# A change to a kernel

A Trainium2 kernel in Tile. Each change is traced through the code before it is run; then its result is given, and at the end why.

## The inputs

From the reference program:

~~~python
D_MODEL = 1024
BATCH = 1
SEQ = 512
DEPTH = 1
GRID_W = 64
CTX_LEN = 256
HEAD_DIM = 64
N_HEADS = 16
N_KV_HEADS = 4
GROUP = N_HEADS // N_KV_HEADS
ATTN_W = N_HEADS * HEAD_DIM
KV_W = N_KV_HEADS * HEAD_DIM
WINDOW = 128
ATTN_BLOCK = 128
ATTN_SCALE = HEAD_DIM ** -0.5
ROPE_BASE = 10000.0
ROPE_PAIRS = HEAD_DIM // 4
POOL_WINDOWS = (2, 4, 8, 16)
N_POOL_GROUPS = len(POOL_WINDOWS)
POOL_W = D_MODEL
POOL_GROUP_W = POOL_W // N_POOL_GROUPS
IN_W = ATTN_W + 2 * KV_W + POOL_W + 2 * D_MODEL
SPLIT_POINTS = (ATTN_W, ATTN_W + KV_W, ATTN_W + 2 * KV_W,
                ATTN_W + 2 * KV_W + POOL_W, ATTN_W + 2 * KV_W + POOL_W + D_MODEL)
N_EXPERTS = 32
TOP_K = 4
D_FF = D_MODEL
SWIGLU_ALPHA = 1.702
SWIGLU_LIMIT = 7.0
EXPERT_BLOCK = 128
NORM_EPS = 1e-5
NEG_INF = -1e30
kernel_name = 'hybrid_dit_gqa_pool_moe_block'
_drawn_inputs = setup_inputs
def setup_inputs(seed: int = 0) -> dict:
    key = jax.random.key(seed)
    ks = jax.random.split(key, 24)
    def nrm(k, shape, scale):
        return jax.random.normal(k, shape, jnp.float32) * scale
    D = D_MODEL
    return {
        'x': nrm(ks[0], (BATCH, SEQ, D), 1.0),
        'c': nrm(ks[1], (BATCH, D), 1.0),
        'ctx': nrm(ks[2], (BATCH, CTX_LEN, D), 1.0),
        'c_ctx': nrm(ks[3], (D,), 1.0),
        'w_ada': nrm(ks[4], (DEPTH, D, 6 * D), 0.5 * D ** -0.5),
        'b_ada': nrm(ks[5], (DEPTH, 6 * D), 0.02),
        'norm1_g': 1.0 + nrm(ks[6], (DEPTH, D), 0.02),
        'norm2_g': 1.0 + nrm(ks[7], (DEPTH, D), 0.02),
        'w_in': nrm(ks[8], (DEPTH, D, IN_W), D ** -0.5),
        'b_in': nrm(ks[9], (DEPTH, IN_W), 0.02),
        'attn_sink': nrm(ks[10], (DEPTH, N_HEADS), 0.5),
        'w_pool': nrm(ks[11], (DEPTH, N_POOL_GROUPS, POOL_GROUP_W, POOL_GROUP_W), POOL_GROUP_W ** -0.5),
        'pool_scale': 1.0 + nrm(ks[12], (DEPTH, POOL_W), 0.02),
        'w_attn_br': nrm(ks[13], (DEPTH, ATTN_W, D), ATTN_W ** -0.5),
        'w_pool_br': nrm(ks[14], (DEPTH, POOL_W, D), POOL_W ** -0.5),
        'w_out': nrm(ks[15], (DEPTH, D, D), D ** -0.5),
        'w_router': nrm(ks[16], (DEPTH, D, N_EXPERTS), D ** -0.5),
        'b_router': nrm(ks[17], (DEPTH, N_EXPERTS), 0.01),
        'w_gu': nrm(ks[18], (DEPTH, N_EXPERTS, D, 2 * D_FF), D ** -0.5),
        'b_gu': nrm(ks[19], (DEPTH, N_EXPERTS, 2 * D_FF), 0.02),
        'w_down': nrm(ks[20], (DEPTH, N_EXPERTS, D_FF, D), D_FF ** -0.5),
        'b_down': nrm(ks[21], (DEPTH, N_EXPERTS, D), 0.02),
        'final_g': 1.0 + nrm(ks[22], (D,), 0.02),
    }
def setup_inputs(seed=0):
    import zlib
    import numpy as np
    out = dict(_drawn_inputs(seed))
    spreads = {}
    factors = {'ctx': 3.335,
     'norm1_g': 8.0,
     'norm2_g': 19.682,
     'b_in': 6.552,
     'attn_sink': 8.0,
     'pool_scale': 7.963,
     'b_router': 48.84,
     'b_gu': 42.091,
     'b_down': 64.0,
     'final_g': 8.326}
    for name, (base, spread) in spreads.items():
        noise = np.random.default_rng([zlib.crc32(name.encode()), seed]).standard_normal(out[name].shape)
        drawn = base * np.exp(spread * noise) if base else spread * noise
        out[name] = __import__('jax').numpy.asarray(drawn.astype(out[name].dtype))
    for name, factor in factors.items():
        out[name] = (out[name] * factor).astype(out[name].dtype)
    return out
~~~

## The kernel

This version passes the check below. Parts that the changes do not touch are left out, as marked.

~~~python
from functools import partial
from contextlib import ExitStack
import numpy as np
import concourse.bass as bass
import concourse.tile as tile
from concourse import mybir
from concourse._compat import with_exitstack
F32 = mybir.dt.float32
F32R = mybir.dt.float32r
BF = mybir.dt.bfloat16
I32 = mybir.dt.int32
U32 = mybir.dt.uint32
# ... lines 13 to 15 left out
P = 128
D = 1024
L = 512
LC = 256
KT = D // P
NT = L // P
NTC = LC // P
HD = 64
NKV = 4
# ... lines 25 to 27 left out
NE = 32
TOPK = 4
CAP = 96
NBL = -(-L // CAP) - 1
MAXB = L * TOPK // CAP
LIMIT = 7.0
ALPHA = 1.702
# ... lines 35 to 38 left out
OQ, OK, OV, OU, OGA, OGP = 0, 1024, 1280, 1536, 2560, 3584
R_C, R_CC, R_N1, R_PS, R_BIN, R_BADA, R_END = 0, 8, 16, 24, 32, 68, 108
def shape_constants():
    pos = np.arange(L)
# ... lines 43 to 54 left out
    for g, w in enumerate(POOL_W):
        lo = np.clip(pos - w // 2, 0, L)
        hi = np.clip(pos + w // 2, 0, L)
# ... lines 58 to 60 left out
def body(ctx, tc, x, c, cx, c_ctx, w_ada, b_ada, norm1_g, norm2_g, w_in, b_in, attn_sink, w_pool,
# ... lines 62 to 70 left out
    w_gu, b_gu, w_down, b_down = w_gu[0], b_gu[0], w_down[0], b_down[0]
    out = out[0]
    cp = ctx.enter_context(tc.tile_pool(name="cp", bufs=1))
    sp = ctx.enter_context(tc.tile_pool(name="sp", bufs=1))
    wk = ctx.enter_context(tc.tile_pool(name="wk", bufs=1))
    ps = ctx.enter_context(tc.tile_pool(name="ps", bufs=1, space=bass.MemoryType.PSUM))
    dp = ctx.enter_context(tc.tile_pool(name="dp", bufs=1, space=bass.MemoryType.DRAM))
    def slot(i, shape, dt, name):
        return sp.tile(shape, dt, tag=f"s{i}", name=name)
    wac = {"i": 0}
    def wa(shape, dt, name, i=None):
        if i is None:
            i = wac["i"] % 2
            wac["i"] += 1
        return wk.tile(shape, dt, tag=f"wa{i}", bufs=1, name=name)
    def wb(shape, dt, name):
        return wk.tile(shape, dt, tag="wb", bufs=5, name=name)
    def small(shape, dt, name, bufs=4):
        return wk.tile(shape, dt, tag=f"sm_{name}", bufs=bufs, name=name)
    def ps_s(name):
        return ps.tile([P, 1024], F32, tag="S", bufs=2, name=name)
# ... lines 92 to 97 left out
    def split(hi, lo, raw, eng="act"):
# ... lines 99 to 105 left out
    def mm3(o, lh, ll, rh, rl, n, last=True, first=True):
# ... lines 107 to 113 left out
    ident = cp.tile([P, P], F32, name="ident")
    dve.tensor_scalar(ident, jp, 0.0, None, op0=ALU.is_equal)
# ... lines 116 to 135 left out
        raw = slot(RD[ring["r"] % len(RD)], [P, KT, 256], F32, name)
# ... lines 137 to 139 left out
    def hw(shape, dt, name):
        return wk.tile(shape, dt, tag="hw", bufs=4, name=name)
    def halves(raw, m, eng="act"):
        hi = hw([P, KT, P], F32R, "whi")
        lo = hw([P, KT, P], F32R, "wlo")
# ... lines 145 to 160 left out
    bv = wk.tile([1, 256], F32, tag="tv", bufs=1, name="bv")
# ... lines 162 to 167 left out
        act.activation(t, pt, AF.Identity, bias=bcol(off, m), scale=1.0)
# ... lines 169 to 183 left out
    def x_load(i):
        src = x if i < 2 else cx
        r0 = i * 256 if i < 2 else 0
        nc.sync.dma_start(xt[i], src[r0:r0 + 256].rearrange("(t p) n -> p t n", p=P))
    def wada_load(j):
        for part in (1, 0):
            i = (13, 14, 15, "wa", "wa")[(2 * j + 1 - part) % 5]
            raw = wa([P, KT, 256], F32, "wada") if i == "wa" else slot(i, [P, KT, 256], F32, "wada")
            c0 = part * D + j * 256
# ... lines 193 to 203 left out
        raw = wad.pop((j, 1))
# ... lines 205 to 341 left out
    def k_mm(m):
        wh, wl = kw[m]
# ... lines 344 to 378 left out
    def ada_load(q, s_):
        c0 = 2 * D + q * 256
        raw = slot(s_, [P, KT, 256], F32, "wada2")
# ... lines 382 to 394 left out
    def ada_out(q, raw):
        part, cc = divmod(q, 4)
# ... lines 397 to 462 left out
    def b_out1(U):
        U["tv"] = wk.tile([64, L], F32, tag="tv", bufs=1, name="tv")
# ... lines 465 to 483 left out
    post, lazy, due, cnt = [], [], [], [0]
# ... lines 485 to 560 left out
    tiles, srcs = [], []
# ... lines 562 to 566 left out
    for g in range(NKV):
        if g + 1 < NKV:
            c0 = OQ + (g + 1) * 256
            add_pair(w_in[:, c0:c0 + 256], [q_epi(g + 1, m) for m in range(2)])
        for _ in range(2):
            c0 = (OGA, OGP)[gi // KT] + (gi % KT) * P
# ... lines 573 to 578 left out
    def s_split(i, part):
# ... lines 580 to 585 left out
        hi, lo = wsp[i]
        src = raws[r][:, k, m * P:(m + 1) * P]
# ... lines 588 to 594 left out
    def stream():
        for i, (r, m, epi) in enumerate(tiles):
            while wdone.get(i, 0) < 2:
                run_lazy(1)
            hi, lo = wsp.pop(i)
# ... lines 600 to 623 left out
    at = [None] * NKV
    with tc.manual_schedule():
# ... lines 626 to 650 left out
        st = stream()
# ... lines 652 to 654 left out
        for u in range(NU + 2):
            Bp, Bu, A = Bu, A, (unit(u) if u < NU else None)
            g, n = divmod(u, 4)
            if u < NU and n == 0:
                if g + 1 < NKV:
                    qs_[g + 1] = slot(18 + (g + 1) % 2, [P, GRP, L], F32R, "qs")
            for k in range(SL):
                run_post()
                if Bu and Bu["n"] == 0 and k == 3:
                    at[Bu["g"]] = slot(4 + Bu["g"], [P, 2, 2, L], F32R, f"at{Bu['g']}")
                if A and k < GRP:
                    A["S", k] = ps_s("S")
                    att_scores(A["S", k], qs_[g], A["g"], A["n"], k, A["lo"], A["nl"])
# ... lines 668 to 674 left out
                q = ada_at.get(u - 1)
                if k == 5 and q is not None:
# ... lines 677 to 683 left out
                if A and 1 <= k <= GRP:
                    a_exp(A, k - 1, A.pop(("S", k - 1)))
# ... lines 686 to 695 left out
                for d in [d for d in due if d[0] <= cnt[0]]:
                    lazy.append(d[1])
                    due.remove(d)
                if k == 5 and q is not None:
# ... lines 700 to 702 left out
                if k == 0 and q is not None:
                    for kk in ADN[k]:
                        ada_mul_d(araw[q], kk)
                q = ada_at.get(u)
                if k and q is not None:
                    if k == 3:
                        ada_mul_p(araw[q])
                    for kk in ADN[k]:
                        ada_mul_d(araw[q], kk)
                wsum += FPW[k] * UW.get(u, 1.0)
# ... lines 713 to 724 left out
        lazy.extend(f for _, f in due)
        run_lazy(99)
    qs = qs_[3]
    if "kk" in dbg:
        for v in range(2):
            nc.sync.dma_start(dbg["kk"][v, :, :, 0:L], kkx[v].bitcast(F32))
            nc.sync.dma_start(dbg["kk"][v, :, :, L:], kkc[:, v].bitcast(F32))
# ... lines 732 to 734 left out
    if "at" in dbg:
        for g in range(NKV):
            nc.sync.dma_start(dbg["at"][g], at[g].bitcast(F32))
        return
    def bc_row(ap1d, n):
        return bass.AP(tensor=ap1d.tensor, offset=ap1d.offset, ap=[[0, P], [1, n]])
    inv = [slot(("17a", "17b")[i], [P, 2, L], F32, "inv") for i in range(2)]
    for i in range(2):
        nc.sync.dma_start(inv[i].rearrange("p g l -> p (g l)"),
                          bass.AP(tensor=cinv_t.tensor, offset=cinv_t.offset + 2 * i * L, ap=[[0, P], [1, 2 * L]]))
    po = [None] * 4
    mix = []
    def mix_g(g, df, wph, wpl):
        pg = slot(13 + g, [P, 2, 2, L], F32R, f"po{g}")
        po[g] = pg
        for m in range(2):
            ms = slice(m * P, (m + 1) * P)
# ... lines 752 to 755 left out
            act.activation(pg[:, 0, m, :], pt, AF.Copy, bias=0.0, scale=sc)
            dve.scalar_tensor_tensor(pg[:, 1, m, :], pt, sc, pg[:, 0, m, :].bitcast(F32),
                                     op0=ALU.mult, op1=ALU.subtract)
    for g, w in list(enumerate(POOL_W))[::-1]:
        raw = load_w(w_in[:, OU + g * 256:OU + (g + 1) * 256], "wu_")
        wpr = wk.tile([P, 2, 256], F32, tag="pl", bufs=3, name="wpr")
        nc.sync.dma_start(wpr, w_pool[g].rearrange("(k p) n -> p k n", p=P))
        wph = wk.tile([P, 2, 256], F32R, tag="ph", bufs=3, name="wph")
        wpl = wk.tile([P, 2, 256], F32R, tag="pl", bufs=3, name="wpl")
        split(wph, wpl, wpr)
        df = slot(18 + g % 2, [P, 2, 2, L], F32R, "diff")
        for m in range(2):
            wh, wl = halves(raw, m)
            pt = ps_any("ups")
            mm3(pt, wh, wl, hxa(0), hxa(1), KT)
            buf = wa([P, 3, L + 2 * PAD], F32, "ubuf")
# ... lines 772 to 774 left out
            act.activation(up[:, PAD:PAD + L], pt, AF.Identity, bias=bcol(OU, 2 * g + m), scale=1.0)
# ... lines 776 to 788 left out
        if mix:
            mix.pop()()
# ... lines 791 to 793 left out
    rowb = [wa([P, 2, D], F32, f"rowb{i}") for i in range(2)]
    g1b, s2b, t2b = rowb[0][:, 0], rowb[0][:, 1], rowb[1][:, 0]
    mg0 = [slot(("17a", "17b")[v], [P, 2, L], F32R, f"mg0{v}") for v in range(2)]
    mg = [slot(18 + i, [P, 2, 2, L], F32R, f"mg{i}") for i in range(2)]
    mgx = [[wk.tile([P, L], F32R, tag=("ph", "pl")[v], bufs=3, name="mgx") for m in range(2)]
# ... lines 799 to 803 left out
    ga_t = [slot(i, [P, 4, L], F32, f"gatedA{i}") for i in range(2)]
    def br_load(c8):
        wbr, cc = (w_attn_br, w_pool_br)[c8 // 4], c8 % 4
        return load_w(wbr[:, cc * 256:(cc + 1) * 256], "wbr_")
    def br_gate(mm):
        sg_ = wb([P, L], F32, "sg")
# ... lines 810 to 818 left out
    def wo_load(i):
        src = w_out[:, i * 256:(i + 1) * 256]
        if i > 1:
            return load_w(src, "wo")
        raw = slot(2 + i, [P, KT, 256], F32, "wo")
        nc.sync.dma_start(raw, src.rearrange("(k p) n -> p k n", p=P))
        return raw
    def wo_split(i, j):
        if j == 0:
            wsh[i] = slot((4, 6, 2, 0)[i], [P, KT, 256], F32R, f"woh{i}")
            ws[i] = slot((5, 7, 3, 1)[i], [P, KT, 256], F32R, f"wol{i}")
        k = slice(4 * j, 4 * j + 4)
        split(wsh[i][:, k], ws[i][:, k], wor[i][:, k])
    raw, braw, sgs = None, br_load(0), br_gate(0)
    adas = {NADA: ada_load(NADA, 2), NADA + 1: ada_load(NADA + 1, 3)}
    for dst, part in ((g1b, 2), (t2b, 3)):
        nc.sync.dma_start(dst, bc_row(adad[part - 2], D))
    for i in range(2 * KT):
# ... lines 837 to 843 left out
        act.activation(sg_, sg_, AF.Sigmoid)
        wh, wl = halves(raw, i % 2)
        pt = ps_any("brps")
        src = at if i < KT else po
        mm3(pt, wh, wl, hsel(src, 0), hsel(src, 1), KT)
        (fin_a if i < KT else fin_p)(i % KT, pt, sg_)
        if i == 1:
            mix.pop()()
        if i == 4:
            nc.sync.dma_start(s2b, bc_row(adad[2], D))
# ... lines 854 to 863 left out
        if q < 16:
# ... lines 865 to 867 left out
            else:
                ada_out(q, adas.pop(q))
# ... lines 870 to 880 left out
    h2d = dp.tile([L, D], F32, name="h2d")
    acc = dp.tile([L, D], F32, name="acc")
    for j in range(2):
        wo_split(3, j)
    n2row = hw([P, D], F32, "n2row")
# ... lines 886 to 889 left out
    dve.tensor_scalar(s2b, s2b, 1.0, None, op0=ALU.add)
    nc.sync.dma_start(n2row, bc_row(norm2_g[0], D))
    dve.tensor_mul(s2b, s2b, n2row)
    iota32 = cp.tile([P, NE], F32, name="iota32")
    pool.iota(iota32, pattern=[[1, NE]], base=0, channel_multiplier=0, allow_small_or_imprecise_dtypes=True)
    iota128 = cp.tile([P, P], F32, name="iota128")
    pool.iota(iota128, pattern=[[1, P]], base=1, channel_multiplier=0, allow_small_or_imprecise_dtypes=True)
    pcol = cp.tile([NE, 1], F32, name="pcol")
    pool.iota(pcol, pattern=[[0, 1]], base=0, channel_multiplier=1, allow_small_or_imprecise_dtypes=True)
    tokc = cp.tile([P, NT], F32, name="tokc")
    pool.iota(tokc, pattern=[[P, NT]], base=-int(BIG), channel_multiplier=1,
# ... lines 901 to 907 left out
    Mb = cp.tile([P, NT, NE], BF, name="Mb")
    G = cp.tile([P, NT, NE], F32, name="G")
    rank1 = cp.tile([P, NT, NE], F32, name="rank1")
    ss4 = cp.tile([P, NT, 4], F32, name="ss4")
    ss2 = cp.tile([P, NT], F32, name="ss2")
    rs2 = cp.tile([P, NT], F32, name="rs2")
    X1, H2, TK = [None] * NT, [None] * NT, [None] * NT
    ht = slot(16, [P, 2, KT, P], F32, "h2T")
    def w_load(t):
        xh = slot(13 + t % 3, [P, 2, D], F32, "xh")
        X1[t], H2[t] = xh[:, 0], xh[:, 1]
        nc.sync.dma_start(X1[t], x[t * P:(t + 1) * P])
    def n2_s(t, i):
        cs = slice(i * 256, (i + 1) * 256)
        dve.tensor_mul(H2[t][:, cs], X1[t][:, cs], s2b[:, cs])
    def w_out_q(t, i, late=False):
        ts, cs = slice(t * P, (t + 1) * P), slice(i * 256, (i + 1) * 256)
# ... lines 925 to 930 left out
        jk = wb([P, 256], F32, "jk")
# ... lines 932 to 937 left out
    def n2_h(t):
        h2 = H2[t]
        for i in range(2):
            cs = slice(i * L, (i + 1) * L)
            dve.scalar_tensor_tensor(h2[:, cs], h2[:, cs], rs2[:, t:t + 1], t2b[:, cs], op0=ALU.mult,
                                     op1=ALU.add)
# ... lines 944 to 947 left out
    def h2tr(t):
        h2, hv = H2[t], ht[:, t % 2]
        for i in range(2):
            pt = ps_s("h2ps")[:, 0:L]
            for k in range(4):
                pe.transpose(pt[:, k * P:(k + 1) * P], h2[:, (4 * i + k) * P:(4 * i + k + 1) * P], ident)
            act.copy(hv[:, 4 * i:4 * i + 4, :].rearrange("p k t -> p (k t)"), pt)
    def lgt(t):
# ... lines 956 to 959 left out
        lt_ = wk.tile([NE, P], F32, tag="ot", bufs=1, name="lgT")
        act.activation(lt_, pl_[0:NE, 0:P], AF.Identity, bias=br, scale=1.0)
        TK[t] = pl_, lt_
    def lgt_t(t):
        pl_, lt_ = TK[t]
        pe.transpose(pl_[:, P:P + NE], lt_, ident[0:NE, 0:NE])
# ... lines 966 to 969 left out
    def topk(*ts):
# ... lines 971 to 973 left out
        for k, t in enumerate(ts):
# ... lines 975 to 977 left out
        dve.tensor_scalar(nv, v8[:, :, 0], -1.0, None, op0=ALU.mult)
        ex = small([P, 2, TOPK], F32, "ex", 2)[:, 0:n]
        sm = small([P, 2], F32, "sm", 2)[:, 0:n]
        for k in range(n):
            act.activation(ex[:, k], v8[:, k, 0:TOPK], AF.Exp, bias=nv[:, k:k + 1], scale=1.0,
                           accum_out=sm[:, k:k + 1])
        oh4 = wb([P, 2, TOPK, NE], F32, "oh4")[:, 0:n]
        for k in range(n):
            dve.tensor_tensor(oh4[:, k], iota32[:, None, :].to_broadcast([P, TOPK, NE]),
                              i8[:, k, 0:TOPK, None].to_broadcast([P, TOPK, NE]), op=ALU.is_equal)
# ... lines 988 to 991 left out
    def tab_rank(t, eng):
        oh4 = TK[t][5][:, 0]
        bt = tab["b", t] = wb([P, TOPK, 3, NE], F32R, "tabB")
        dve.tensor_scalar(bt[:, :, 0, :], oh4, tokc[:, t:t + 1], None, op0=ALU.mult)
        rj = small([P, TOPK], F32, "rj", 2)
        tmp = wb([P, TOPK, NE], F32, "tabR")
        dve.tensor_mul(tmp, oh4, rank1[:, t, None, :].to_broadcast([P, TOPK, NE]))
        dve.reduce_sum(rj, tmp, axis=AX.X)
        at_ = tab["a", t] = wb([P, TOPK, CAP], F32R, "tabA")
        for j in range(TOPK):
            eng.tensor_scalar(at_[:, j, :], iota128[:, 0:CAP], rj[:, j:j + 1], None, op0=ALU.is_equal)
    def gates(t):
        a, b, n, sm, ex, oh4 = TK[t]
        dve.reciprocal(sm, sm)
        dve.tensor_mul(ex, ex, sm[:, :, None].to_broadcast([P, n, TOPK]))
        dve.tensor_mul(oh4, oh4, ex[:, :, :, None].to_broadcast([P, n, TOPK, NE]))
# ... lines 1008 to 1013 left out
    def tab_mm(t):
# ... lines 1015 to 1017 left out
        for j in range(TOPK):
            pe.matmul(tab["ps"][0:CAP, 0:3 * NE], tab["a", t][:, j, :],
                      tab["b", t][:, j].rearrange("p c e -> p (c e)"),
                      start=t == 0 and j == 0, stop=t == NT - 1 and j == TOPK - 1)
    def tab_out():
        o = tab["ps"][0:CAP, 0:3 * NE].rearrange("p (c e) -> p c e", c=3)
        dve.tensor_scalar(igs[0:CAP], o[:, 0, :], BIG, None, op0=ALU.add)
    def tab_gt():
        o = tab["ps"][0:CAP, 0:3 * NE].rearrange("p (c e) -> p c e", c=3)
        dve.reduce_sum(gts[0:CAP], o[:, 1:3, :].rearrange("p c e -> p e c"), axis=AX.X)
        dve.tensor_scalar(ltok[0:CAP], o[:, 0, NE - 1:NE], BIG, None, op0=ALU.add)
    def rnk(t):
        pr = ps_any("rkps")
        for tt in range(t):
# ... lines 1032 to 1055 stand in the diff
    g2r = hw([P, D], F32, "g2r")
    nc.sync.dma_start(g2r, bc_row(adad[3], D))
    ltok = cp.tile([P, 1], F32, name="ltok")
    def gather(ig):
        xg = xgb[mr["x"] % 2][0:CAP]
        mr["x"] += 1
        pool.indirect_dma_start(out=xg, out_offset=None, in_=h2d,
                                in_offset=bass.IndirectOffsetOnAxis(ap=ig, axis=0),
                                bounds_check=L - 1, oob_is_err=False)
        return xg
    def dyn_gather(dr, dc):
        oh = wk.tile([P, NT, CAP], F32R, tag="ph", bufs=3, name="oh")
        for t in range(NT):
            pool.tensor_scalar(oh[:, t, :], iota128[:, 0:CAP], dr[:, t:t + 1], None, op0=ALU.is_equal)
        sl = ps_b("PT", "slps")
        for t in range(NT):
            pe.matmul(sl[0:CAP, 0:4], oh[:, t, :], dc[:, t, :], start=t == 0, stop=t == NT - 1)
        ig = small([P, 1], I32, "ig")[0:CAP]
        dve.tensor_scalar(ig, sl[0:CAP, 0:1], BIG, None, op0=ALU.add)
        gt = small([P, 1], F32, "gt")[0:CAP]
        dve.reduce_sum(gt, sl[0:CAP, 2:4], axis=AX.X)
        return gather(ig), ig, gt
    def trans_split(src, hi, lo):
        pt = ps_b("PT", "trps")
        for k in range(4):
            pe.transpose(pt[:, k * CAP:(k + 1) * CAP], src[:, k * P:(k + 1) * P], ident[0:CAP, 0:CAP])
        split(hi, lo, pt[:, 0:4 * CAP].rearrange("p (k s) -> p k s", k=4))
    def prep_x(xg, i, xT):
        ks = slice(4 * i, 4 * i + 4)
# ... lines 1085 to 1099 stand in the diff
                                compute_op=ALU.add)
    bdn = []
    idt = cp.tile([P, NT], I32, name="idt")
    pool.iota(idt, pattern=[[P, NT]], base=0, channel_multiplier=1)
    abt = {}
    def f_gT():
        for i in range(2):
            bdn.append(wk.tile([NE, L], F32, tag="pl", bufs=3, name="bdn"))
            nc.sync.dma_start(bdn[i], b_down[:, i * L:(i + 1) * L])
        abt["gT"] = wk.tile([NE, L], F32, tag="pl", bufs=3, name="gT")
        pt = ps_b("PT", "gTps")
        for t in range(NT):
            pe.transpose(pt[0:NE, t * P:(t + 1) * P], G[:, t, :], ident)
        act.copy(abt["gT"], pt[0:NE, :])
    def f_abm(t, i):
        pt = ps_b("PT", "abps")
        pe.matmul(pt, abt["gT"][:, t * P:(t + 1) * P], bdn[i], start=True, stop=True)
        abt["ps"] = pt
    def f_abv(t, i):
        if i == 0:
            abt["y"] = hw([P, D], F32, "y")
# ... lines 1121 to 1180 stand in the diff
        cs = slice(n * L, (n + 1) * L)
        dve.scalar_tensor_tensor(st["y"][:, cs], st["dn"][n], st["gt"], g2r[0:CAP, cs], op0=ALU.mult,
                                 op1=ALU.mult)
        if st is ST[-1]:
            act.copy(fin["y"][0:CAP, 0, cs], st["y"][:, cs])
            if n == 0:
                fin_lo(st, 0)
        elif n == 1:
# ... lines 1189 to 1200 stand in the diff
    def fin_lo(st, n):
        cs = slice(n * L, (n + 1) * L)
        dve.tensor_sub(fin["y"][0:CAP, 1, cs], st["y"][:, cs], fin["y"][0:CAP, 0, cs].bitcast(F32))
    def fin_add(i, t):
        cs = slice(i * L, (i + 1) * L)
        pt = ps_s("fin")[:, 0:L] if t % 2 else ps_b("PT", "fin")
        xt_ = fin["x"][t]
        for v in range(2):
            pe.matmul(pt, fin["o"][0:CAP, t * P:(t + 1) * P], fin["y"][0:CAP, v, cs], start=v == 0, stop=v == 1)
        dve.tensor_add(xt_[:, 0, cs], xt_[:, 0, cs], pt)
        act.activation(fin["j"][:, cs], xt_[:, 0, cs], AF.Square, accum_out=ss3[:, t, i:i + 1])
        if t == 3:
            pool.tensor_mul(xt_[:, 1, cs], xt_[:, 0, cs], fin["g"][:, cs])
    def fin_out():
        xs, ssum = fin["x"], small([P, NT], F32, "fsum", 2)
        dve.reduce_sum(ssum, ss3, axis=AX.X)
        rsqrt(rs3, ssum, NT, "fin")
        for t in (0, 3, 1, 2):
            if t == 3:
                act.activation(xs[t][:, 1], xs[t][:, 1], AF.Copy, scale=rs3[:, t:t + 1])
            else:
                dve.scalar_tensor_tensor(xs[t][:, 1], xs[t][:, 0], rs3[:, t:t + 1], fin["g"], op0=ALU.mult,
                                         op1=ALU.mult)
            nc.sync.dma_start(out[t * P:(t + 1) * P], xs[t][:, 1])
    def fin_rest(first):
        for t in range(2):
            fin_add(0, t)
        if first:
            fin_lo(ST[-1], 1)
# ... lines 1230 to 1234 left out
    ss3 = cp.tile([P, NT, 2], F32, name="ss3")
    rs3 = cp.tile([P, NT], F32, name="rs3")
    def fin_oh():
        it = wk.tile([P, L], F32, tag="pl", bufs=3, name="iota512")
        pool.iota(it, pattern=[[1, L]], base=0, channel_multiplier=0, allow_small_or_imprecise_dtypes=True)
        fin["o"] = wk.tile([P, L], F32R, tag="pl", bufs=3, name="ohT")
        dve.tensor_scalar(fin["o"][0:CAP], it[0:CAP], ltok[0:CAP], None, op0=ALU.is_equal)
    def f_gather(e):
        st = ST[e]
        st["iscat"], st["gt"] = igs[0:CAP, e:e + 1], gts[0:CAP, e:e + 1]
        st["xg"] = gather(st["iscat"])
    def f_x(st, i):
        if i == 0:
            st["xT"] = new_xT()
        prep_x(st["xg"], i, st["xT"])
# ... lines 1250 to 1252 left out
    def f_cm():
        lt["p"] = ps_b("PT", "cnt")
        for t in range(NT):
            pe.matmul(lt["p"][0:NE, 0:1], Mb[:, t, :], onesb[:, 0:1], start=t == 0, stop=t == NT - 1)
    def f_cv():
        lw = lt["lw"] = wk.tile([NE, P], F32, tag="ot", bufs=1, name="lw")
        cnt, nb, fl = lw[:, 0:1], lw[:, 1:2], lw[:, 3:3 + NBL]
        dve.tensor_copy(cnt, lt["p"][0:NE, 0:1])
        dve.tensor_scalar(fl, iota32[0:NE, 1:NBL + 1], float(CAP), None, op0=ALU.mult)
# ... lines 1262 to 1265 left out
    def f_sm():
# ... lines 1267 to 1269 left out
    def f_sv():
# ... lines 1271 to 1277 left out
        dve.scalar_tensor_tensor(oh_, d_, 0.0, oh_, op0=ALU.is_ge, op1=ALU.mult)
        dve.tensor_scalar(lw[:, 64:64 + MAXB], oh_, pcol, None, op0=ALU.mult)
        dve.tensor_scalar(d_, d_, 1.0, float(CAP), op0=ALU.add, op1=ALU.mult)
        dve.tensor_mul(lw[:, 64 + MAXB:64 + 2 * MAXB], d_, oh_)
    def f_lm():
        lt["p"] = ps_b("PT", "lst2")
        pe.matmul(lt["p"][:, 0:2 * MAXB], onesf[0:NE, :], lt["lw"][:, 64:64 + 2 * MAXB], start=True, stop=True)
    def f_lv():
        dve.tensor_copy(lst.rearrange("p a b -> p (a b)"), lt["p"][:, 0:2 * MAXB])
# ... lines 1287 to 1361 stand in the diff
        for t in range(3):
            w_load(t)
        for c in range(2):
            do_load(c)
        for q, (t, i) in enumerate(units):
            w_out_q(t, i, q >= 14)
            if q in (3, 7):
                n2_r(t)
# ... lines 1370 to 1374 left out
            if q == 7:
                lgt(0)
                w_load(3)
            if q == 8:
                lgt_t(0)
                topk(0)
            if q == 9:
                h2tr(1)
# ... lines 1383 to 1395 stand in the diff
                lgt_t(1)
                topk(1)
            if q == 13:
                rnk(1)
                n2_r(2)
                tab_rank(1, pool)
                gates(1)
# ... lines 1403 to 1410 stand in the diff
        n2_r(3)
        n2_s(3, 2)
        n2_s(3, 3)
# ... lines 1414 to 1421 stand in the diff
        tab_mm(1)
        lgt(2)
        h2tr(3)
        lgt_t(2)
        topk(2)
        lgt(3)
        rnk(2)
        tab_rank(2, pool)
        gates(2)
        lgt_t(3)
        topk(3)
        do_hi(2)
        rnk(3)
        tab_mm(2)
        tab_rank(3, dve)
        gates(3)
        tab_mm(3)
# ... lines 1439 to 1445 stand in the diff
        do_lo(2)
        gates_g(2)
        gates_g(3)
# ... lines 1449 to 1478 stand in the diff
            nc.sync.dma_start(brow, b_gu[bass.ds(e, 1), :])
            dr = wb([P, NT], F32, "dr")
            thr = wb([P, 1], F32, "thr")
            dve.tensor_copy(thr, lst[:, 1, bass.ds(it, 1)])
            dve.tensor_copy(dr, rank1.rearrange("p t e -> p e t")[:, bass.ds(e, 1), :])
            dve.tensor_scalar(dr, dr, thr, None, op0=ALU.subtract)
            dg = wb([P, NT], F32, "dg")
            dve.tensor_copy(dg, G.rearrange("p t e -> p e t")[:, bass.ds(e, 1), :])
            dc = wb([P, NT, 4], F32R, "dc")
            dve.tensor_copy(dc[:, :, 0], tokc)
            dve.tensor_scalar(dc[:, :, 1], tokc, 0.0, None, op0=ALU.mult)
            dve.tensor_copy(dc[:, :, 2], dg)
            dve.tensor_sub(dc[:, :, 3], dg, dc[:, :, 2].bitcast(F32))
            def dbias(o, c0):
                pe.matmul(o, ones1[:, 0:CAP], brow[:, c0:c0 + L], start=False, stop=True)
            xg, iscat, gt = dyn_gather(dr, dc)
            xT = new_xT()
# ... lines 1496 to 1509 stand in the diff
        'w_pool', 'pool_scale', 'w_attn_br', 'w_pool_br', 'w_out', 'w_router', 'b_router', 'w_gu', 'b_gu',
        'w_down', 'b_down', 'final_g']
_OUTS = [((1, L, D), 'float32')]
def kernel(**inputs):
    import concourse.bacc as bacc
    from concourse.bass_utils import run_bass_kernel_spmd
    nc = bacc.Bacc("TRN2", target_bir_lowering=False, num_devices=1)
# ... lines 1517 to 1519 left out
    for name, a in named:
        arrays[f"in_{name}_dram"] = a
        args.append(nc.dram_tensor(f"in_{name}_dram", a.shape, mybir.dt.from_np(a.dtype),
                                   kind="ExternalInput").ap())
    for i, (shape, dtype) in enumerate(_OUTS):
        dt = mybir.dt.from_np(np.dtype(dtype))
        args.append(nc.dram_tensor(f"out_{i}_dram", shape, dt, kind="ExternalOutput").ap())
# ... lines 1527 to 1530 left out
~~~

## The check

Each version is built for the chip and then run in the instruction-level simulator with its race detector on. The run must end, and the outputs must be finite and agree with the reference within bounds. A version can fail by a data race, a semaphore race, a deadlock, NaN or inf, wrong values, a read of memory that it has not written, or a refusal by the build. The simulator fills memory that was never written with NaN and refuses most reads of bytes that still belong to an earlier tile. Tile gives a tile its slot at its first write; tiles of one tag take their slots in the order in which the code first writes them, while other ready work may be reordered; a deadlock over slots is found when the kernel is built.

## Change 1, to the kernel above

~~~diff
--- before.py
+++ after.py
@@ -1032,24 +1032,23 @@
             pe.matmul(pr[:, 0:NE], onesb, Mb[:, tt, :], start=tt == 0, stop=False)
         pe.matmul(pr[:, 0:NE], lstr, Mb[:, t, :], start=t == 0, stop=True)
         dve.scalar_tensor_tensor(rank1[:, t, :], pr[:, 0:NE], 1.0, Mb[:, t, :], op0=ALU.add, op1=ALU.mult)
-    RS, HS, LS = (9, "wa1", 4, 10, 5, 6, 3, 2), (7, 0, 1, 18), (14, 19, 16, 13)
-    R0 = (9, 10, 4, 5, 6, 3, 2)
+    RS, HS = (9, 10, 4, 5, 14, 6, 3, 2, 19, "wa1", 16), (7, 0, 1, 18)
     mr = {"r": 0, "h": 0, "x": 0}
     def mload(src):
-        r = mr["r"]
-        i = R0[r] if r < len(R0) else RS[(r - len(R0)) % len(RS)]
-        raw = wa([P, 4, L], F32, "mw", 1) if i == "wa1" else slot(i, [P, 4, L], F32, "mw")
+        i = RS[mr["r"] % len(RS)]
         mr["r"] += 1
+        raw = wa([P, 2, D], F32, "mw", 1) if i == "wa1" else slot(i, [P, 2, D], F32, "mw")
         nc.sync.dma_start(raw, src)
         return raw
+    def hi_tile():
+        mr["h"] += 1
+        return slot(HS[(mr["h"] - 1) % len(HS)], [P, 2, D], F32R, "mwh")
     def msplit(raw):
-        hi = slot(HS[mr["h"] % len(HS)], [P, 4, L], F32R, "mwh")
-        lo = slot(LS[mr["h"] % len(LS)], [P, 4, L], F32R, "mwl")
-        mr["h"] += 1
+        hi, lo = hi_tile(), raw.bitcast(F32R)
         split(hi, lo, raw)
         return hi, lo
-    selm = cp.tile([2 * NE, NE], F32R, name="selm")
-    dve.tensor_add(selm, ident[0:2 * NE, 0:NE], ident[0:2 * NE, NE:2 * NE])
+    selm = cp.tile([P, NE], F32R, name="selm")
+    dve.tensor_add(selm, ident[:, 0:NE], ident[:, NE:2 * NE])
     xgb = [hw([P, D], F32, f"xgb{i}") for i in range(2)]
     for i in range(2):
         pool.memset(xgb[i][0:CAP], 0.0)
@@ -1085,15 +1084,17 @@
         trans_split(xg[:, i * L:(i + 1) * L], xT[:, 0, ks, :], xT[:, 1, ks, :])
     def new_xT():
         return wa([P, 2, KT, CAP], F32R, "xT", 0)
-    def new_aT(j):
-        return slot(("17a", "17b")[j], [P, 2, 4, CAP], F32R, f"aT{j}")
-    def mm_chunk(o, lhs, kh, w, first, last):
+    def mm_chunk(os_, lhs, w, first, last, by_half=False):
         wh, wl = w
-        for k in range(4):
-            kk = 4 * kh + k
-            for a, b in ((0, wh), (1, wh), (0, wl)):
-                pe.matmul(o, lhs(a, kk), b[:, k, :], start=first and k == 0 and a == 0 and b is wh,
-                          stop=last and k == 3 and b is wl)
+        seq = [(k, a, b, j) for a, b in ((0, wh), (1, wh), (0, wl)) for k in range(2) for j in range(2)]
+        if by_half:
+            seq = sorted(seq, key=lambda x: x[3])
+        seen, left = set(), [x[3] for x in seq]
+        for k, a, b, j in seq:
+            left.remove(j)
+            pe.matmul(os_[j], lhs(a, k), b[:, k, j * L:(j + 1) * L], start=first and j not in seen,
+                      stop=last and j not in left)
+            seen.add(j)
     def scatter(y, iscat):
         pool.indirect_dma_start(out=acc, out_offset=bass.IndirectOffsetOnAxis(ap=iscat, axis=0),
                                 in_=y, in_offset=None, bounds_check=L - 1, oob_is_err=False,
@@ -1121,60 +1122,64 @@
         dve.tensor_mul(abt["y"][:, i * L:(i + 1) * L], abt["ps"], g2r[:, i * L:(i + 1) * L])
         if i:
             scatter(abt["y"], idt[:, t:t + 1])
-    def chunk_src(e, kind, j, kh):
-        if kind == "d":
-            src, c0 = w_down, j * L
-        else:
-            src, c0 = w_gu, (D if kind == "l" else 0) + j * L
-        rows = slice(kh * 512, (kh + 1) * 512)
+    def chunk_src(e, kind, kk):
+        src, c0 = (w_down, 0) if kind == "d" else (w_gu, D if kind == "l" else 0)
+        rows = slice(kk * 256, (kk + 1) * 256)
         if isinstance(e, int):
-            return src[e, rows, c0:c0 + L].rearrange("(k p) n -> p k n", p=P)
-        return src[bass.ds(e, 1), rows, c0:c0 + L].rearrange("o (k p) n -> p (o k) n", p=P)
+            return src[e, rows, c0:c0 + D].rearrange("(k p) n -> p k n", p=P)
+        return src[bass.ds(e, 1), rows, c0:c0 + D].rearrange("o (k p) n -> p (o k) n", p=P)
     bg = {}
     def bg_load():
-        bg["r"] = slot(18, [2 * NE, 2 * D], F32, "bgr")
+        bg["r"] = slot(18, [P, 2 * D], F32, "bgr")
+        pool.memset(bg["r"][2 * NE:], 0.0)
         for i in range(2):
             nc.sync.dma_start(bg["r"][i * NE:(i + 1) * NE, :], b_gu)
     def bg_hi():
-        bg["h"] = slot(15, [2 * NE, 2 * D], F32R, "bgh")
+        bg["h"] = slot(15, [P, 2 * D], F32R, "bgh")
         act.copy(bg["h"], bg["r"])
     def bg_lo():
         hl = slice(NE, 2 * NE)
         dve.tensor_sub(bg["h"][hl], bg["r"][hl], bg["h"][hl].bitcast(F32))
     def sbias(e):
         def f(o, c0):
-            pe.matmul(o, selm[:, e:e + 1].to_broadcast([2 * NE, CAP]), bg["h"][:, c0:c0 + L], start=False,
+            pe.matmul(o, selm[:, e:e + 1].to_broadcast([P, CAP]), bg["h"][:, c0:c0 + L], start=False,
                       stop=True)
         return f
-    def chunk_mm(st, kind, j, kh, w):
+    def chunk_mm(st, kind, kk, w):
+        first, last = kk == 0, kk == 3
         if kind == "d":
-            if kh == 0 and j == 0:
+            if first:
                 st["dn"] = [ps_b(("PV", "PJ")[q], "dn")[0:CAP] for q in range(2)]
-            mm_chunk(st["dn"][j], lambda a, kk: st["aT"][kh][:, a, kk - 4 * kh, :], kh, w, kh == 0, kh == 1)
+            mm_chunk(st["dn"], lambda a, k: st["aT"][kk // 2][:, a, kk % 2 * 2 + k, :], w, first, last,
+                     last and st is ST[-1])
             return
-        if kh == 0:
-            st[kind] = ps_s("gu")[0:CAP, 0:L]
-        mm_chunk(st[kind], lambda a, kk: st["xT"][:, a, kk, :], kh, w, kh == 0, False)
-        if kh == 1:
-            st["bias"](st[kind], (D if kind == "l" else 0) + j * L)
+        if first:
+            st[kind] = ps_s("gu")[0:CAP, :]
+        halves_ = [st[kind][:, j * L:(j + 1) * L] for j in range(2)]
+        mm_chunk(halves_, lambda a, k: st["xT"][:, a, 2 * kk + k, :], w, first, False)
+        if last:
+            for j in range(2):
+                st["bias"](halves_[j], (D if kind == "l" else 0) + j * L)
     def f_gm(st):
-        st["gm"] = wb([P, L], F32, "gm")[0:CAP]
+        gs = slot(13, [P, 2, D], F32, "gs")
+        st["gm"], st["sl"] = gs[0:CAP, 0], gs[0:CAP, 1]
         dve.tensor_scalar(st["gm"], st["g"], LIMIT, None, op0=ALU.min)
     def f_sgm(st):
-        st["sgm"] = wb([P, L], F32, "sgm")[0:CAP]
-        act.activation(st["sgm"], st["gm"], AF.Sigmoid, scale=ALPHA)
+        act.activation(st["sl"], st["gm"], AF.Sigmoid, scale=ALPHA)
     def f_gs(st):
-        dve.tensor_mul(st["gm"], st["gm"], st["sgm"])
+        dve.tensor_mul(st["gm"], st["gm"], st["sl"])
     def f_av(st):
-        ln = wb([P, L], F32, "ln")[0:CAP]
-        dve.tensor_scalar(ln, st["l"], LIMIT, -LIMIT, op0=ALU.min, op1=ALU.max)
-        st["av"] = wk.tile([P, L], F32, tag="tv", bufs=1, name="av")[0:CAP]
-        dve.scalar_tensor_tensor(st["av"], ln, 1.0, st["gm"], op0=ALU.add, op1=ALU.mult)
+        dve.tensor_scalar(st["sl"], st["l"], LIMIT, -LIMIT, op0=ALU.min, op1=ALU.max)
+        dve.scalar_tensor_tensor(st["gm"], st["sl"], 1.0, st["gm"], op0=ALU.add, op1=ALU.mult)
     def f_aT(st, j):
         if j == 0:
-            st["aT"] = [None, None]
-        st["aT"][j] = new_aT(j)
-        trans_split(st["av"], st["aT"][j][:, 0], st["aT"][j][:, 1])
+            if st is ST[-1]:
+                both = wa([P, 2, 2, 4, CAP], F32R, "aTe", 0)
+                st["aT"] = [both[:, 0], both[:, 1]]
+            else:
+                st["aT"] = [slot(i, [P, 2, 4, CAP], F32R, "aT") for i in ("17a", "17b")]
+        t = st["aT"][j]
+        trans_split(st["gm"][:, j * L:(j + 1) * L], t[:, 0], t[:, 1])
     def f_y(st, n):
         if n == 0:
             st["y"] = hw([P, D], F32, "y")[0:CAP]
@@ -1189,12 +1194,13 @@
             scatter(st["y"], st["iscat"])
     fin = {}
     def fin_load():
-        fin["y"] = slot(3, [P, 2, D], F32R, "yhl")
-        fin["g"] = slot(2, [P, D], F32, "fgr")
+        s_ = [RS[i % len(RS)] for i in range(len(chunks) - len(RS), len(chunks))]
+        fin["y"] = slot(s_[4], [P, 2, D], F32R, "yhl")
+        gj = slot(s_[3], [P, 2, D], F32, "fgj")
+        fin["g"], fin["j"] = gj[:, 0], gj[:, 1]
         nc.sync.dma_start(fin["g"], bc_row(final_g, D))
-        fin["j"] = slot(7, [P, D], F32, "fjk")
-        fin["x"] = [slot((4, 10, 5, 6)[t], [P, 2, D], F32, "fx") for t in range(NT)]
-        fx_load()
+        fin["x"] = [wa([P, 2, D], F32, "fx", 1) if i == "wa1" else slot(i, [P, 2, D], F32, "fx")
+                    for i in (s_[0], s_[1], s_[2], s_[5])]
     def fx_load():
         for t in range(NT):
             nc.sync.dma_start(fin["x"][t][:, 0], acc[t * P:(t + 1) * P])
@@ -1287,75 +1293,59 @@
         dve.tensor_copy(lsti[:, 0:MAXB], lt["p"][0:1, 0:MAXB])
     def f_regs():
         lt["n"] = nc.values_load(lsti[0:1, MAXB:MAXB + 1], min_val=0, max_val=MAXB)
-    GU = [(kind, j, kh) for j in range(2) for kind in "gl" for kh in range(2)]
-    DN = [("d", n, kh) for kh in range(2) for n in range(2)]
     ST = [dict(bias=sbias(e)) for e in range(NE)]
     chunks = []
-    for e in range(NE + 1):
-        if e < NE:
-            chunks += [(e,) + s_ for s_ in GU[0:2]]
-        if e > 0:
-            chunks += [(e - 1,) + s_ for s_ in DN[2:4]]
-        if e < NE:
-            chunks += [(e,) + s_ for s_ in GU[2:8] + DN[0:2]]
+    for e in range(NE):
+        chunks += [(e, kind, kk) for kind in "gl" for kk in range(4)]
+        if e:
+            chunks += [(e - 1, "d", kk) for kk in range(4)]
+    chunks += [(NE - 1, "d", kk) for kk in range(4)]
+    idx = {c: i for i, c in enumerate(chunks)}
+    nch = len(chunks)
     raws, spl = {}, {}
     def do_load(c):
-        if c < len(chunks):
+        if c < nch:
             raws[c] = mload(chunk_src(*chunks[c]))
     def do_hi(c):
-        if c < len(chunks):
+        if c < nch:
             raw = raws.pop(c)
-            hi = slot(HS[mr["h"] % len(HS)], [P, 4, L], F32R, "mwh")
-            lo = slot(LS[mr["h"] % len(LS)], [P, 4, L], F32R, "mwl")
-            mr["h"] += 1
+            hi = hi_tile()
             act.copy(hi, raw)
-            spl[c] = (hi, lo, raw)
+            spl[c] = (hi, raw.bitcast(F32R), raw)
     def do_lo(c, eng=dve):
-        if c < len(chunks):
+        if c < nch:
             hi, lo, raw = spl[c]
             eng.tensor_sub(lo, raw, hi.bitcast(F32))
     RGE = 12
-    PLO = (381,)
     due = {}
-    early = (f_gm, f_abv, f_cv, f_sv, f_lv)
     def at(c, fn, *a):
         due.setdefault(c, []).append((fn, a))
-    base = 0
     for e in range(NE):
-        st, n = ST[e], base
-        w = 2 if e else 0
-        pos = lambda s_: n + s_ - (0 if s_ < 2 else 2 - w)
-        nx = pos(12)
-        at(pos(2 if e else 4), f_gm, st), at(pos(2 if e else 4), f_sgm, st), at(pos(3 if e else 5), f_gs, st)
-        last = e == NE - 1
-        at(pos(6), f_av, st)
-        if not last:
-            at(pos(8), f_aT, st, 0)
-        at(pos(8), f_gm, st), at(pos(8), f_sgm, st), at(pos(9), f_gs, st)
-        if last:
-            at(pos(8), f_aT, st, 0)
-        at(pos(10), f_av, st)
-        at(pos(11) if last else nx, f_aT, st, 1)
-        at(nx + (1 if last else 3), f_y, st, 0), at(nx + (2 if last else 4), f_y, st, 1)
-        if not last:
-            at(pos(10), f_x, ST[e + 1], 0), at(pos(11), f_x, ST[e + 1], 1)
+        st = ST[e]
+        g, l, d = (idx[e, kind, 0] for kind in "gld")
+        at(g + 4, f_gm, st), at(g + 4, f_sgm, st), at(g + 5, f_gs, st)
+        at(l + 4, f_av, st)
+        t0 = idx[e + 1, "g", 0] if e + 1 < NE else l + 4
+        at(t0 + 1, f_aT, st, 0), at(t0 + 2, f_aT, st, 1)
+        at(d + 4, f_y, st, 0), at(d + 4, f_y, st, 1)
+        if e + 1 < NE:
+            x0 = idx[e - 1, "d", 0] if e else l + 4
+            at(x0 + (1 if e else 0), f_x, ST[e + 1], 0), at(x0 + (2 if e else 0), f_x, ST[e + 1], 1)
+        if e + 2 < NE:
+            at(g + 3, f_gather, e + 2)
         if e == 1:
-            at(pos(5), f_gT)
+            at(g + 1, f_gT)
         if 2 <= e < 2 + NT:
-            at(pos(5), f_abm, e - 2, 0), at(pos(7), f_abv, e - 2, 0)
-            at(pos(9), f_abm, e - 2, 1), at(pos(10), f_abv, e - 2, 1)
+            at(g + 1, f_abm, e - 2, 0), at(g + 3, f_abv, e - 2, 0)
+            at(l + 1, f_abm, e - 2, 1), at(l + 3, f_abv, e - 2, 1)
         if e == 8:
-            at(pos(5), f_cm), at(pos(7), f_cv), at(pos(9), f_sm), at(pos(10), f_sv)
+            at(g + 1, f_cm), at(g + 3, f_cv), at(l + 1, f_sm), at(l + 3, f_sv)
         if e == 9:
-            at(pos(5), f_lm), at(pos(7), f_lv)
+            at(g + 1, f_lm), at(g + 3, f_lv)
         if e == RGE:
-            at(pos(5), f_regs)
-        if e + 2 < NE:
-            at(pos(7), f_gather, e + 2)
-        if last:
-            at(nx, fin_oh), at(nx, fin_load)
-        base = nx
-    LR, LS_ = len(RS), len(HS) - 1
+            at(g + 1, f_regs)
+    at(nch - 6, fin_oh), at(nch - 5, fin_load), at(nch - 2, fx_load)
+    LS_ = len(HS) - 1
     with tc.manual_schedule():
         units = [(t, i) for t in range(2) for i in range(4)] + [(t, i) for i in range(2) for t in (2, 3)]
         units += [(t, i) for t in (2, 3) for i in (2, 3)]
@@ -1383,13 +1373,14 @@
                 do_load(2)
                 do_load(3)
             if q == 10:
+                do_load(4)
                 rnk(0)
                 tab_rank(0, pool)
                 gates(0)
                 gates_g(0)
             if q == 11:
                 lgt(1)
-                do_load(4)
+                do_load(5)
                 do_hi(0)
                 do_lo(0, pool)
             if q == 12:
@@ -1403,8 +1394,8 @@
                 gates_g(1)
             if q == 14:
                 n2_h(2)
-                do_load(5)
                 do_load(6)
+                do_load(7)
         acc_out(2)
         h2_out(2)
         h2tr(2)
@@ -1414,8 +1405,8 @@
         n2_h(3)
         h2_out(3)
         bg_load()
-        do_load(7)
         do_load(8)
+        do_load(9)
         do_hi(1)
         do_lo(1, pool)
         tab_mm(0)
@@ -1439,7 +1430,7 @@
         tab_out()
         f_gather(0)
         f_gather(1)
-        do_load(9)
+        do_load(10)
         acc_out(3)
         bg_hi()
         tab_gt()
@@ -1449,30 +1440,18 @@
         for i in range(2):
             f_x(ST[0], i)
         bg_lo()
-        do_load(10)
-        nc_ = len(chunks)
-        los = {c: [c + LS_] for c in range(nc_)}
-        los[nc_ - 5], los[nc_ - 4], los[nc_ - 3] = [], [nc_ - 2], [nc_ - 1]
-        for c in range(nc_ + 1):
+        for c in range(nch + 1):
             do_hi(c + LS_)
-            fs = due.pop(c, [])
-            tail = c >= nc_ - 8
-            for fn, a in fs:
-                if fn in early or tail:
-                    fn(*a)
-            for cc in los.get(c, []):
-                do_lo(cc, pool if cc in PLO else dve)
-            do_load(c + LS_ + LR)
-            for fn, a in fs:
-                if fn not in early and not tail:
-                    fn(*a)
-            if c < len(chunks):
-                e, kind, j, kh = chunks[c]
-                chunk_mm(ST[e], kind, j, kh, spl.pop(c)[0:2])
+            for fn, a in due.pop(c, []):
+                fn(*a)
+            do_lo(c + LS_)
+            if c < nch:
+                e, kind, kk = chunks[c]
+                chunk_mm(ST[e], kind, kk, spl.pop(c)[0:2])
+                do_load(c + len(RS))
         fin_rest(True)
-        HS, LS, RS = (0, 1), LS[0:2], (9, 13)
+        HS, RS = (0, 1), (9, 10)
         mr["r"] = 0
-        R0 = ()
         with tc.For_i(0, lt["n"], 1) as it:
             e = nc.values_load(lsti[0:1, bass.ds(it, 1)], min_val=0, max_val=NE - 1)
             brow = slot(15, [1, 2 * D], F32, "brow")
@@ -1496,14 +1475,18 @@
             for i in range(2):
                 prep_x(xg, i, xT)
             st = dict(xT=xT, iscat=iscat, gt=gt, bias=dbias)
-            for kind, j, kh in GU + DN:
-                chunk_mm(st, kind, j, kh, msplit(mload(chunk_src(e, kind, j, kh))))
-                if kind == "g" and kh == 1:
+            for kind in "gld":
+                for kk in range(4):
+                    chunk_mm(st, kind, kk, msplit(mload(chunk_src(e, kind, kk))))
+                if kind == "g":
                     f_gm(st), f_sgm(st), f_gs(st)
-                if kind == "l" and kh == 1:
-                    f_av(st), f_aT(st, j)
-                if kind == "d" and kh == 1:
-                    f_y(st, j)
+                for j in range(2):
+                    if kind == "l":
+                        if j == 0:
+                            f_av(st)
+                        f_aT(st, j)
+                    if kind == "d":
+                        f_y(st, j)
             fx_load()
             fin_rest(False)
 _INS = ['x', 'c', 'ctx', 'c_ctx', 'w_ada', 'b_ada', 'norm1_g', 'norm2_g', 'w_in', 'b_in', 'attn_sink',
~~~

### Trace

1. Hunks in diff order.
 - mload, msplit: `RS` becomes 11 slots and `LS` goes. Raw is [P,2,D], and lo is `raw.bitcast(F32R)`. hi comes from `HS` = (7,0,1,18).
 - `selm` widens to 128 rows.
 - `mm_chunk`: two PSUM halves, k in 0..1. The `new_aT` helper goes.
 - `chunk_src`, `chunk_mm`: 256 rows × 1024 columns. g and l each take one [P,1024] S tile, and dn stays in PV and PJ.
 - bg tiles: 128 rows with a memset of rows 64 and up.
 - `f_gm`..`f_aT`: one `gs` tile in slot 13; aT goes in 17a/17b, or wa0 for the last expert.
 - `fin_load`: slots computed from `RS`. `fx_load` is scheduled on its own.
 - Chunk list and `due` table rewritten; preload calls shifted.
 - Main loop order changed. Dynamic loop: `HS, RS = (0, 1), (9, 10)`.

2. In-place lo. `eng.tensor_sub(lo, raw, hi.bitcast(F32))` writes each element over its own source. hi was copied from raw earlier by `act.copy(hi, raw)`, and Tile orders that read before the overwrite. A matmul with `wl` reads the raw bytes after the sub. The arithmetic is the same as before.

3. `selm`: row p, column j is `ident[p,j] + ident[p,32+j]`, so it is 1 for p = j and p = 32+j and zero for rows 64..127. The `bg["r"]` rows 64..127 are zeroed by `pool.memset(bg["r"][2 * NE:], 0.0)`, which starts at partition 64 in SBUF. `act.copy` carries them to `bg["h"]`. No NaN is multiplied by zero.

4. `mm_chunk`: for kk = 0 the order is (k0,j0), (k0,j1), (k1,j0) and so on. `start=first and j not in seen` fires once per half. A half of the [P,1024] fp32 tile is 2 KiB, one bank, so one start does not clear the other half's bits. g and l pass `last=False`, and the bias matmul sets stop. x index 2*kk+k matches rows kk*256. For d, kk=3,k=1 gives aT[1] index 3, which is correct.

5. Chunk count: 32·8 + 31·4 + 4 = 384. For e ≥ 1, g starts at 12e−4 and l at 12e; d(e) starts at 12e+16 up to e = 30. e=31 has g 368, l 372, d 380, and d(30) is 376.

6. Ring, first trips: raws 0..10 are loaded before the loop. At c=0, hi(3) goes to slot 18 after `bg_lo`, and load 11 goes to slot 9 after chunk 0's matmuls. Middle, c=100: hi(103) takes the slot of hi(99), used one trip before, and load 111 takes the slot of raw 100. Both close.

7. Preload: slots 4 and 5 are taken at q=9, after (3,0), the last unit with i=0. Slot 6 at q=11 follows (3,1). Slots 3 and 2 at q=14 follow (3,2). Slot 19 follows all units and slot 16 follows `lgt(3)`. Slot 14 at q=10 follows `h2tr(1)`; the other readers of that xh may be in lines 1370 to 1374, which are left out.

8. Activation path. `f_gm` is at g+4 and `f_av` at l+4. `f_aT(e)` is at 12e+9 and 12e+10, and the next `f_gm` at 12e+12, so slot 13 is free in time. d(e−1) ends at 12e+7, before 17a is rewritten. xT(e) is last read at 12e+3, and `f_x(e+1)` writes it at 12e+5. For e=31 the aTe tile goes to wa0 at 377, after xT's last use at 375. Gather(e+2) at 12e−1 follows the `f_x(e)` at 12e−6.

9. PT between `f_abm` (12e−3) and `f_abv` (12e−1): `f_aT(e−1,1)` at 12e−2 takes another PT tile. Whether PT has two buffers stands in left-out lines, so this stays open.

10. Tail slots. At `fin_load` (c=379), `s_` covers i = 373..383. 373 = 33·11 + 10, so s_[0] = RS[10] = 16. Then s_[1] = RS[0] = 9, s_[2] = RS[1] = 10, s_[3] = 4, s_[4] = 5, s_[5] = RS[4] = 14. Therefore `fin["x"]` for t = 0..3 sits in slots 16, 9, 10, 14. Chunks 373..378 have been multiplied by c=379, so within the static part these slots are free, and `fx_load` at 382 follows `f_y(30)` at 380.

11. Does the dynamic loop disturb them? It sets `HS, RS = (0, 1), (9, 10)` and `mr["r"] = 0`. Its first `mload` asks for `slot(9, [P, 2, D], F32, "mw")` and the second for slot 10. Pool `sp` has `bufs=1`, so tag s9 has one slot, held by `fin["x"][1]`; s10 is held by `fin["x"][2]`.

12. When are those released? The loop body ends with `fx_load()`, which writes `fin["x"][t][:, 0]` in the same tile objects, and `fin_rest(False)`, which reads them. The release of `fin["x"][1]` therefore waits for accesses inside the loop. Could the scheduler move that `fx_load` ahead of `mload`? It reads `acc`, which `scatter(st["y"], st["iscat"])` in the body's `f_y` writes. That y comes from matmuls over weights loaded into slots 9 and 10. The write to slot 9 needs the release, the release needs `fx_load`, and `fx_load` needs the scatter. The cycle does not depend on the order chosen.

13. Does the old code contain the same overlap? Its fx tiles were in (4, 10, 5, 6), y in 3, g in 2 and j in 7, while its loop used 9, 13, 0, 1, 14 and 19, which is disjoint. The overlap is new. The loop is traced once whatever `lt["n"]` is, so a zero trip count does not hide it. The other loop slots (0, 1, 13, 15, 17a, 17b, wa0) miss y in 5 and gj in 4.

14. Weighing: the PT question is only possible. The slot cycle on s9 and s10 follows from printed lines on every schedule and is met while the kernel is built. The forecast is a deadlock over slots.

Verdict before the run: it deadlocks (chance of passing: 4 in 100).

### Result

The version deadlocked.

~~~text
DeadlockException: Deadlock detected!
Tile mw_14238 (needed by I-14239, InstDMACopy from kernel.py::1041) is waiting for a slot of tag 's9' of pool 'sp' (bufs=1); all of that tag's slots are held by fx_14020.
If the tiles on a line above must be live at the same time, raise bufs= for their tag or give some of them another tag.
  line 1510, in kernel: with tile.TileContext(nc) as tc:
~~~

## Trying a fix

Steps 10 to 12 found it: tag 's9' with `bufs=1` is held by fx_14020, `fin["x"][1]`, while `mw_14238`, written at line 1041 by `mload`, waits. The loop's `RS` must avoid every `fin` slot; 6 and 3 are free after chunks 379 and 380.

~~~diff
--- before.py
+++ after.py
@@ -1451,5 +1451,5 @@
                 do_load(c + len(RS))
         fin_rest(True)
-        HS, RS = (0, 1), (9, 10)
+        HS, RS = (0, 1), (6, 3)
         mr["r"] = 0
         with tc.For_i(0, lt["n"], 1) as it:
~~~

The `fin` tiles occupy 16, 9, 10, 14, 5 and 4; the loop now uses 6, 3, 0, 1, 13, 15, 17a, 17b and wa0, with no overlap. Both raw slots already hold tiles of this shape, so no space is added. The hidden risks are the PT lifetime left open in step 9, and a race or wrong value in the in-place low parts. Neither shows in the printed lines, so a pass is likely. Chance of passing: 85 in 100.

The patched version was refused by the build.

~~~text
DOES NOT COMPILE: [INTERNAL_ERROR] [NCC_INLA001] Unhandled exception with message: === BIR verification failed ===
Reason: Instruction output is consumed by FP32r matmult I-5807 but is not rounded to FP32r
Instruction: I-4953
Opcode: DMACopy
Instruction Source: (DMACopy: I-4953)Source Kernel "kernel:"File "kernel.py",line 1041
Output index: 0
Argument AP:
Access Pattern: [[2048,128],[1024,2],[1,1024]]
Offset: 0
Memory Location: {mw_4952}@SB<0,146304>(128x8192)#Internal DebugInfo: <mw_4952||[128, 2, 1024]>
[cut]
~~~

### A second try, on top of the first

The slot deadlock is gone, so the first repair held; a fault it hid now shows. The message, which is cut, says that DMACopy I-4953 from line 1041, the DMA in `mload`, writes mw_4952 without rounding to FP32r, while matmul I-5807 consumes it as FP32r. The DMA fills a raw declared `F32`; `do_hi` passes `raw.bitcast(F32R)` as lo, and `mm_chunk` multiplies that as `wl`. The subtraction lies between them, yet the refusal names the DMA. The change made lo share raw's tile; `msplit` repeats the slip. A repair must stop the FP32r read of raw. Separate lo tiles would undo the larger ring. Both operands of the `wl` product can be read as F32, the mode `dbias` likely uses inside the same accumulation group.

~~~diff
--- before.py
+++ after.py
@@ -1045,5 +1045,5 @@
         return slot(HS[(mr["h"] - 1) % len(HS)], [P, 2, D], F32R, "mwh")
     def msplit(raw):
-        hi, lo = hi_tile(), raw.bitcast(F32R)
+        hi, lo = hi_tile(), raw
         split(hi, lo, raw)
         return hi, lo
@@ -1093,5 +1093,6 @@
         for k, a, b, j in seq:
             left.remove(j)
-            pe.matmul(os_[j], lhs(a, k), b[:, k, j * L:(j + 1) * L], start=first and j not in seen,
+            xl = lhs(a, k).bitcast(F32) if b is wl else lhs(a, k)
+            pe.matmul(os_[j], xl, b[:, k, j * L:(j + 1) * L], start=first and j not in seen,
                       stop=last and j not in left)
             seen.add(j)
@@ -1312,5 +1313,5 @@
             hi = hi_tile()
             act.copy(hi, raw)
-            spl[c] = (hi, raw.bitcast(F32R), raw)
+            spl[c] = (hi, raw, raw)
     def do_lo(c, eng=dve):
         if c < nch:
~~~

No FP32r matmul reads a raw tile any more: hi is a separate F32R tile, and the low product is F32 on both sides. Tiles, slots, matmul calls and start flags stay as they were, and the low part loses no digits. New risks are a left-out `split` that expects an F32R lo and FP32 products mixed into FP32r groups. Values and races have still not been checked by any run. Chance of passing: 77 in 100.

The patched version passed the check.

The pass confirms that, with both patches in, the check meets neither the slot deadlock nor the rounding refusal; no run tested a hunk of the second patch alone, and the patched version was not run on a chip. It cures both faults without added order and keeps the 11-slot ring. It gives up FP32r for the low-weight product. The mode of `ones1` and the body of `split` were guesses at left-out lines. The literal `(6, 3)` still has to be kept clear of the `fin_load` slots by hand.

## Why change 1 failed

Two rules decide the case. The first comes from `bufs=1` and the first message: a tile needs a slot that no live tile holds. Before the change, the tail tiles and the loop used disjoint literal slots.

The second comes from the build's refusal: a weight load whose tile an FP32r matmul consumes has to be written as FP32r. The later subtraction did rewrite the raw tile through an F32R view, but the load stayed a plain F32 write of the same tile, and the build named that load. Before the change, `lo` had its own F32R tile from `LS`, and no DMA wrote it. The patched version leaves the raw tile F32 and reads it with an F32 view of the other operand, so the program itself changes and the rule no longer applies to the load.

On a chip. The build stops while the instructions are being ordered, so no program exists and nothing reaches a chip.

The trace in hindsight. The forecast of a deadlock was right, and steps 10 to 12 decided it. It was not the only fault. Step 2 followed the order and the arithmetic of the in-place low part but did not ask which dtype the load gave the tile, and the refusal after the first repair rested on that. Step 7 rested on left-out lines for slot 14. Step 9 left the buffer count of PT open; the patched version keeps the positions of `f_abm`, `f_aT` and `f_abv` and passed, so that order holds for the check, though the printed lines still do not give the count. The slot 10 conflict of step 11 was not in the message, and the patched version has neither conflict.

To carry over. When a change computes tail slots from a ring and a later loop reuses literal slot numbers, evaluate the modulo and compare the loop's slots with every tile that the loop still reads or writes at its end. When it also reuses a loaded tile in place as an FP32r operand, check the dtype of every write to that tile, the load included.
